# A change to a kernel

A Trainium2 kernel in raw Bass. Each change is traced through the code before it is run; then its result is given, and at the end why.

## The inputs

From the reference program:

~~~python
D_MODEL = 2048
BATCH = 1
SEQ = 256
DEPTH = 1
D_CONV = 512
N_CONV_GROUPS = 4
D_ATT = 1024
N_HEADS = 8
HEAD_DIM = 128
D_CFM = 512
N_CFM_GROUPS = 4
D_MIX = D_CONV + D_ATT + D_CFM
D_IN = 3 * D_CONV + 3 * D_ATT + 2 * D_CFM
SHORT_CONV_W = 3
CFM_CONV_W = 31
MOBA_BLOCK = 256
MOBA_TOPK = 3
Q_CHUNK = 64
N_GROUPS = 4
EXPERTS_PER_GROUP = 8
N_EXPERTS = N_GROUPS * EXPERTS_PER_GROUP
TOPK_IN_GROUP = 2
D_EXPERT = 512
ROW_BLOCK = 128
EPS = 1e-6
NEG = -1e30
kernel_name = 'hymba_parallel_conv_moba_conformer_hmoe'
_drawn_inputs = setup_inputs
def setup_inputs(seed: int = 0) -> dict:
    key = jax.random.key(seed)
    ks = jax.random.split(key, 20)
    L, D = DEPTH, D_MODEL
    def nrm(k, shape, scale):
        return jax.random.normal(k, shape, jnp.float32) * scale
    return {
        'x': nrm(ks[0], (BATCH, SEQ, D), 1.0),
        'norm1_g': 1.0 + nrm(ks[1], (L, D), 0.01),
        'w_in': nrm(ks[2], (L, D, D_IN), D ** -0.5),
        'conv_a_w': nrm(ks[3], (L, SHORT_CONV_W, D_CONV), SHORT_CONV_W ** -0.5),
        'conv_c_w': nrm(ks[4], (L, CFM_CONV_W, D_CFM), CFM_CONV_W ** -0.5),
        'conv_c_b': nrm(ks[5], (L, D_CFM), 0.01),
        'ln_c_g': 1.0 + nrm(ks[6], (L, D_CFM), 0.01),
        'ln_c_b': nrm(ks[7], (L, D_CFM), 0.01),
        'w_out': nrm(ks[8], (L, D_MIX, D), D_MIX ** -0.5),
        'norm2_g': 1.0 + nrm(ks[9], (L, D), 0.01),
        'router_g_w': nrm(ks[10], (L, D, N_GROUPS), D ** -0.5),
        'router_g_b': nrm(ks[11], (L, N_GROUPS), 0.01),
        'router_e_w': nrm(ks[12], (L, D, N_EXPERTS), D ** -0.5),
        'router_e_b': nrm(ks[13], (L, N_EXPERTS), 0.01),
        'w_gate': nrm(ks[14], (L, N_EXPERTS, D, D_EXPERT), D ** -0.5),
        'w_up': nrm(ks[15], (L, N_EXPERTS, D, D_EXPERT), D ** -0.5),
        'w_down': nrm(ks[16], (L, N_EXPERTS, D_EXPERT, D), D_EXPERT ** -0.5),
        'final_g': 1.0 + nrm(ks[17], (D,), 0.01),
    }
def setup_inputs(seed=0):
    import zlib
    import numpy as np
    out = dict(_drawn_inputs(seed))
    spreads = {}
    factors = {'norm1_g': 2.909,
     'conv_c_b': 3.441,
     'ln_c_g': 14.004,
     'ln_c_b': 49.054,
     'norm2_g': 3.218,
     'router_g_b': 8.883,
     'router_e_b': 19.693,
     'final_g': 180.779}
    for name, (base, spread) in spreads.items():
        noise = np.random.default_rng([zlib.crc32(name.encode()), seed]).standard_normal(out[name].shape)
        drawn = base * np.exp(spread * noise) if base else spread * noise
        out[name] = __import__('jax').numpy.asarray(drawn.astype(out[name].dtype))
    for name, factor in factors.items():
        out[name] = (out[name] * factor).astype(out[name].dtype)
    return out
~~~

## The kernel

This version passes the check below. Parts that the changes do not touch are left out, as marked.

~~~python
from contextlib import ExitStack
import concourse.bass as bass
from concourse import mybir
ALU = mybir.AluOpType
ACT = mybir.ActivationFunctionType
AX = mybir.AxisListType
F32 = mybir.dt.float32
F32R = mybir.dt.float32r
BF16 = mybir.dt.bfloat16
I32 = mybir.dt.int32
U32 = mybir.dt.uint32
P = 128
S = 256
T = S // P
D = 2048
C = D // P
NB = 512
# ... lines 18 to 24 left out
W_ROWS = 64
OVER = SLOTS // W_ROWS - 1
HD = D // 2
EPS = 1e-6
STAGES = 4
CM = C // STAGES
PARTS = 3
CW = C * NB // STAGES
# ... lines 33 to 40 left out
BLOCKS = D // NB
PIECES = 6
RING = 9
EARLY = 7
FIRST_LOADS = EARLY + 1
# ... lines 46 to 51 left out
PIECE = C * NB // 2
PART = PIECE // 2
# ... lines 54 to 63 left out
R_LG, R_LB = R_CB + 1, R_CB + 2
N_PAR = R_LB + 1
def hybrid_moe_program(nc, a, out):
    with ExitStack() as ctx:
        def sb(name, shape, dt=F32):
            return ctx.enter_context(nc.sbuf_tensor(name, shape, dt))
        def sem(name):
            return ctx.enter_context(nc.semaphore(name))
        x_tok = sb("x_tok", [P, T, D])
        with ExitStack() as early:
            bias_d = early.enter_context(nc.sbuf_tensor("bias_d", [P, 3 * P], F32))
            rstdT = early.enter_context(nc.sbuf_tensor("rstdT", [P, S], F32))
            parT = early.enter_context(nc.sbuf_tensor("parT", [P, J, N_PAR], F32))
# ... lines 77 to 84 left out
        with ExitStack() as early:
            h_both = early.enter_context(nc.sbuf_tensor("h_both", [P, C * 2 * S], F32R))
            stage = [early.enter_context(nc.sbuf_tensor(f"stage{m}", [P, CW], F32)) for m in range(STAGES)]
            w_hi = [early.enter_context(nc.sbuf_tensor(f"w_hi{i}", [P, CW], F32R)) for i in range(PARTS)]
            w_lo = [early.enter_context(nc.sbuf_tensor(f"w_lo{i}", [P, CW], F32R)) for i in range(PARTS)]
# ... lines 90 to 102 left out
        def u3(at, a_, b_, pat="p (a b) -> p a b"):
            return zone_u[:, at:at + a_ * b_].rearrange(pat, a=a_)
        hT_hi, hT_lo = (h_both[:, :].rearrange("p (c z s) -> p z c s", c=C, z=2)[:, z] for z in range(2))
        h_tok = u3(0, T, D)
        h_tok_c = zone_u[:, 0:T * D].rearrange("p (t k c) -> p t c k", t=T, c=C)
        x_tok_c = x_tok[:, :, :].rearrange("p t (k c) -> p t c k", c=C)
        x_split = x_parts[:, :].rearrange("p (q z t c k) -> p z t q c k", q=QUARTERS, z=2, t=T, c=CM)
        par = zone_u[0:N_PAR, T * D:T * D + NB]
        rg = zone_u[:, T * D + NB:T * D + NB + C * GROUPS]
        re = zone_u[:, T * D + 2 * NB:T * D + 2 * NB + C * E]
# ... lines 113 to 128 left out
        y_rows = sb("y_rows", [P, HD])
        ident = sb("ident", [P, P])
        warm = sb("warm", [1, 1])
        ones = sb("ones", [P, P])
        before = sb("before", [P, P])
        g1 = sb("g1", [P, C])
# ... lines 135 to 144 left out
        sq_parts = sb("sq_parts", [P, T, BLOCKS])
# ... lines 146 to 155 left out
        sq_final = sb("sq_final", [P, T, D // NB])
# ... lines 157 to 168 left out
        final_w = ring[FINAL_SLOT][:, 0:D]
        sorted_rows = sb("sorted_rows", [P, (C + 1) * SLOTS])
        x_sorted = sorted_rows[:, 0:C * SLOTS].rearrange("p (c n) -> p c n", c=C)
        x_sorted_pad = sorted_rows[:, C * SLOTS:C * SLOTS + P]
        lent_piece = sorted_rows[:, PIECE:2 * PIECE]
        yT_hi, yT_lo = (z[:, :].rearrange("p (c s) -> p c s", c=C) for z in (y_hi, y_lo))
        def x_of(z, t, c):
# ... lines 176 to 181 stand in the diff
        x_loaded = [[sem(f"x_loaded{t}_{h}") for h in range(2)] for t in range(T)]
        w_early = sem("w_early")
# ... lines 184 to 189 stand in the diff
        router_loaded = sem("router_loaded")
        w_loaded = [sem(f"w_loaded{m}") for m in range(STAGES)]
        hi_made = sem("hi_made")
        lo_made = sem("lo_made")
        used = sem("used")
        consts = sem("consts")
        pads = sem("pads")
# ... lines 197 to 218 left out
        sum_sq = sem("sum_sq")
        sq_made = sem("sq_made")
        warm_set = sem("warm_set")
        mean_sq = sem("mean_sq")
        root = sem("root")
        h_ready = sem("h_ready")
        turned = sem("turned")
        short_tap = sem("short_tap")
        turned_dve = sem("turned_dve")
        turned_act = sem("turned_act")
# ... lines 229 to 291 left out
        SS, MS, RT_, RSTD = col(0, 2), col(2, 2), col(4, 2), col(6, 2)
        NMAX, ESUM, ERCP, MAX = (small[:, 8 * i:8 * i + 8] for i in range(1, 5))
# ... lines 294 to 308 left out
        def expert_pieces(e):
            gate, up, down = (a[n][0][bass.ds(e, 1)].rearrange("e (p x) n -> p (e x n)", p=P)
                              for n in ("w_gate", "w_up", "w_down"))
            half = [slice(h * PIECE, (h + 1) * PIECE) for h in range(2)]
            return [w[:, at] for at in half for w in (gate, up)] + [down[:, at] for at in half]
        HALF = (slice(0, PART), slice(PART, PIECE))
        def piece_at(e, k):
# ... lines 316 to 319 left out
            turn, at = divmod(n - FIRST_LOADS, RING)
# ... lines 321 to 324 left out
        def load(sp, b, chunks, first=0):
            for m, src in list(enumerate(chunks))[first:]:
                if not (isinstance(b, int) and b == 0):
                    sp.wait_ge(lo_made, chunk(4 * b + (m - 4)))
# ... lines 329 to 331 left out
                sp.dma_start(dst, src).then_inc(w_loaded[m], 16)
        def split_hi(act, b, br, m):
            act.wait_ge(w_loaded[m], b * 16 + 16)
            if not (isinstance(b, int) and 4 * b + m < PARTS):
                act.wait_ge(used, chunk(4 * b + (m - PARTS)))
            nc.scalar.activation(w_hi[(br + m) % PARTS][:, :], stage[m][:, :], ACT.Copy).then_inc(hi_made, 1)
        def split_lo(dve, b, br, m):
            i = (br + m) % PARTS
            dve.wait_ge(hi_made, chunk(4 * b + m))
            nc.vector.tensor_tensor(w_lo[i][:, :], stage[m][:, :], w_hi[i][:, :].bitcast(F32),
                                    ALU.subtract).then_inc(lo_made, 1)
# ... lines 343 to 351 left out
        def _(sp):
            for t in range(T):
                for h in range(2):
                    at = slice(h * HD, (h + 1) * HD)
                    sp.dma_start(x_tok[:, t, at], a["x"][0, t * P:(t + 1) * P, at]).then_inc(x_loaded[t][h], 16)
            sp.dma_start(g1[:, :], a["norm1_g"][0].rearrange("(p c) -> p c", c=C)).then_inc(g1_loaded, 16)
            chunks = columns(w_in, FIRST_BLOCKS[0])
            for c in range(0, CM, 2):
                sp.dma_start(stage[0][:, c * NB:(c + 2) * NB].rearrange("p (c n) -> p c n", c=2),
                             chunks[0][:, c:c + 2, :]).then_inc(w_loaded[0] if c else w_early, 16)
# ... lines 362 to 390 left out
            sp.wait_ge(lo_made, chunk(LAST_OUT + 1))
            load_piece(slot_of(0, up_last), first[up_last])
            sp.wait_ge(lo_made, chunk(LAST_OUT + 3))
# ... lines 394 to 416 left out
            for h in range(2):
                sp.wait_ge(sorted_done, CM * (h + 1))
# ... lines 419 to 422 left out
            for h in range(2):
                sp.wait_ge(sorted_done, CM * (h + 3))
# ... lines 425 to 472 left out
            sp.dma_start(final_w, a["final_g"].rearrange("(o d) -> o d", o=1).broadcast_to([P, D])).then_inc(fg_loaded, 16)
# ... lines 474 to 481 left out
            for i, (t, at) in enumerate(FINAL_PARTS):
                sp.wait_ge(fin_ready, i + 1)
                sp.dma_start(out[t * P:(t + 1) * P, at], x_tok[:, t, at]).then_inc(stored, 16)
            sp.wait_ge(stored, 16 * len(FINAL_PARTS))
        @block.gpsimd
        def _(pool):
            step = [0]
            def link(ins):
                step[0] += 1
                ins.then_inc(pool_step, 1)
                pool.wait_ge(pool_step, step[0])
            pool.memset(warm[:, :], 1.0).then_inc(warm_set, 1)
            pool.memset(ones[:, :], 1.0).then_inc(consts, 1)
            link(pool.memset(ident[:, :], 0.0))
            pool.affine_select(out=ident[:, :], in_=ident[:, :], compare_op=ALU.not_equal, fill=1.0,
# ... lines 497 to 499 left out
            link(pool.iota(bias_d[:, P:3 * P], pattern=[[1, 2 * P]], base=-P, channel_multiplier=-1,
# ... lines 501 to 505 left out
            link(pool.memset(before[:, :], 1.0))
# ... lines 507 to 510 left out
            link(pool.tensor_copy(before_b[:, :], before[:, :]))
            pool.tensor_tensor(from_b[:, :], ones_b[:, :], before_b[:, :], ALU.subtract).then_inc(consts, 1)
            pool.iota(ramp[:, :], pattern=[[-1, E]], base=E, channel_multiplier=0,
                      allow_small_or_imprecise_dtypes=True).then_inc(consts, 1)
            pool.iota(iota_win[:, :], pattern=[[0, 2], [1, W_ROWS]], base=0, channel_multiplier=0,
                      allow_small_or_imprecise_dtypes=True)
            pool.iota(grp_of[:, :], pattern=[[1, GROUPS], [0, PER_GROUP]], base=0, channel_multiplier=0,
                      allow_small_or_imprecise_dtypes=True).then_inc(consts, 1)
# ... lines 519 to 524 stand in the diff
            pool.tensor_tensor(rw[:, :, 0:GROUPS], rg.rearrange("p (c g) -> p c g", c=C),
                               scale.broadcast_to([P, C, GROUPS]), ALU.mult).then_inc(rw_ready, 1)
            pool.tensor_tensor(rw[:, :, GW:], re.rearrange("p (c g) -> p c g", c=C),
                               scale.broadcast_to([P, C, E]), ALU.mult).then_inc(rw_ready, 1)
            pool.wait_ge(rw_ready, RW_STEPS)
            pool.wait_ge(turned, C // 2)
            pool.wait_ge(par_turned, 1)
# ... lines 532 to 534 left out
        def _(act):
            step = [0]
            def link(ins):
                step[0] += 1
                ins.then_inc(act_step, 1)
                act.wait_ge(act_step, step[0])
            act.wait_ge(warm_set, 1)
            nc.scalar.activation(warm[:, :], warm[:, :], ACT.Sqrt).then_inc(warm_set, 1)
# ... lines 543 to 549 stand in the diff
                act.wait_ge(mean_sq, t + 1)
                nc.scalar.activation(RT_[:, t:t + 1], MS[:, t:t + 1], ACT.Sqrt).then_inc(root, 1)
            def first_chunk_hi(c):
                at = slice(c * NB, (c + 1) * NB)
# ... lines 554 to 576 stand in the diff
            def split_block(b, br, between):
                split_hi(act, b, br, 0)
                split_hi(act, b, br, 1)
                between()
                split_hi(act, b, br, 2)
                split_hi(act, b, br, 3)
            def nothing():
                pass
            def a_out():
                act.wait_ge(pads, 2)
                act.wait_ge(used, chunk(3))
                for j in range(J):
                    nc.scalar.activation(hcT[:, j, TAPS_C - 1:HCW], bank[j][:, S:], ACT.Copy).then_inc(proj_act, 1)
            def gate_out():
                act.wait_ge(used, chunk(7))
                for j in range(J):
                    nc.scalar.activation(tmpT[:, j, :], bank[4 + j][:, S:], ACT.Copy).then_inc(proj_act, 1)
# ... lines 594 to 596 left out
            def cg_out():
                act.wait_ge(used, chunk(11))
                for j in range(J):
                    nc.scalar.activation(zT[:, j, TAPS_A - 1:ZC], bank[j][:, S:], ACT.Copy).then_inc(proj_act, 1)
            def xv_out():
                act.wait_ge(used, chunk(15))
                for j in range(J):
                    nc.scalar.activation(xvT[:, j, :], bank[4 + j][:, S:], ACT.Copy).then_inc(proj_act, 1)
            for b, out_of_former in enumerate((a_out, gate_out, cg_out, xv_out), 1):
                split_block(b, b % 3, out_of_former)
            for m in range(PARTS):
                split_hi(act, N_FIRST, N_FIRST % 3, m)
            act.wait_ge(used, chunk(19))
            for j in range(J):
                nc.scalar.activation(bgT[:, j, :], bank[j][:, S:], ACT.Copy).then_inc(proj_act, 1)
            for j in range(J):
                act.wait_ge(y_f32, j + 1)
                nc.scalar.activation(yT_hi[:, j, :], tmpT[:, j, :], ACT.Copy).then_inc(y_hi_made, 1)
            for f in range(N_HALVES):
                b0, g = f * 3 + N_FIRST, f * HALF_HEADS
                kb, vb, nb = (N_FIRST + 1) % 3, (N_FIRST + 2) % 3, N_FIRST % 3
                split_hi(act, b0, nb, 3)
                split_hi(act, b0 + 1, kb, 0)
                split_hi(act, b0 + 1, kb, 1)
                act.wait_ge(used, chunk(4 * b0 + 3))
                for j in range(J):
                    nc.scalar.activation(qT[:, j, :], bank[4 + j][:, S:], ACT.Copy, scale=float(P) ** -0.5).then_inc(proj_act, 1)
                split_hi(act, b0 + 1, kb, 2)
                split_hi(act, b0 + 1, kb, 3)
                split_hi(act, b0 + 2, vb, 0)
                split_hi(act, b0 + 2, vb, 1)
                act.wait_ge(used, chunk(4 * b0 + 7))
                for j in range(J):
                    nc.scalar.activation(kT[:, j, :], bank[j][:, S:], ACT.Copy).then_inc(proj_act, 1)
                split_hi(act, b0 + 2, vb, 2)
# ... lines 632 to 635 left out
                split_hi(act, b0 + 2, vb, 3)
                for h in range(HALF_HEADS):
                    act.wait_ge(neg_max, g + (h + 1))
                    for lo, hi, i in ((0, P, 2 * h), (P, 3 * P, 2 * h + 1)):
                        nc.scalar.activation(logits[:, h, lo:hi], logits[:, h, lo:hi], ACT.Exp, bias=NMAX[:, i:i + 1],
                                             accum_out=ESUM[:, i:i + 1]).then_inc(exps, 1)
                split_hi(act, b0 + 3, nb, 0)
# ... lines 643 to 645 left out
                split_hi(act, b0 + 3, nb, 1)
                act.wait_ge(used, chunk(4 * b0 + 11))
                for t in range(T):
                    nc.scalar.activation(v_tok[:, t, :], bank[4 + t][:, :], ACT.Copy).then_inc(proj_act, 1)
                for h in range(HALF_HEADS):
                    act.wait_ge(probs_turned, g + (h + 1))
                    nc.scalar.activation(logits[:, h, :], bank[TURN_BANK[h]][:, 0:SOFT], ACT.Copy).then_inc(probsT_ready, 1)
                for h in range(HALF_HEADS):
                    act.wait_ge(att_out, g + (h + 1))
                    nc.scalar.activation(yT_hi[:, bass.ds(g + (J + h), 1), :].rearrange("p a s -> p (a s)"),
                                         bank[OUT_BANK[h]][:, 0:S], ACT.Copy).then_inc(y_hi_made, 1)
                split_hi(act, b0 + 3, nb, 2)
            for j in range(J):
                act.wait_ge(ln_scaled, j + 1)
                nc.scalar.activation(cvT[:, j, :], cvT[:, j, :], ACT.Silu, bias=parT[:, j, R_LB:R_LB + 1],
                                     scale=parT[:, j, R_LG:R_LG + 1]).then_inc(ln_out, 1)
            for j in range(J):
                act.wait_ge(ln_out, j + 1)
                nc.scalar.activation(yT_hi[:, 3 * J + j, :], cvT[:, j, :], ACT.Copy).then_inc(y_hi_made, 1)
            split_hi(act, OUT_BLOCK0, OUT_BLOCK0 % 3, 3)
            nc.scalar.activation(warm[:, :], warm[:, :], ACT.Sqrt)
            def squares(b, t):
# ... lines 668 to 670 left out
                nc.scalar.activation(sq_out[t], x_tok[:, t, b * NB:(b + 1) * NB],
                                     ACT.Square, accum_out=sq_parts[:, t, b:b + 1]).then_inc(sq_made, 1)
            def rows_hi(b, t):
                act.wait_ge(mixed_added, T * b + t + 1)
                nc.scalar.activation(x_block(0, t, b), x_rows(t, b), ACT.Copy).then_inc(x_hi_made, 1)
            def turned_out(b):
                act.wait_ge(x_turned, T * b + 1)
                nc.scalar.activation(xT[:, 0, :], bank[4][:, :], ACT.Copy).then_inc(xT_act, 1)
# ... lines 679 to 685 left out
            def root_of_tile(t):
                act.wait_ge(mean_sq, T + t + 1)
                nc.scalar.activation(RT_[:, t:t + 1], MS[:, t:t + 1], ACT.Sqrt).then_inc(root, 1)
# ... lines 689 to 693 left out
            nc.scalar.activation(xT[:, 1, 0:NB // 2], bank[5][:, 0:NB // 2], ACT.Copy).then_inc(xT_half, 1)
# ... lines 695 to 697 left out
            for t in range(T):
                nc.scalar.activation(gexp[:, t, :], lg[:, t, 0:GW], ACT.Exp, bias=NEG_GM[:, t:t + 1],
                                     accum_out=GSUM[:, t:t + 1]).then_inc(gates_exp, 1)
# ... lines 701 to 703 left out
            def window(t):
                first = act.value_load(start_i[0:1, bass.ds(t, 1)], min_val=0, max_val=SLOTS)
                nc.scalar.activation(win, x_sorted_from(first), ACT.Copy).then_inc(win_ready, 1)
            def silu_rows(t, at=IN_BANK):
                act.wait_ge(root_made, t + 1)
                act.wait_ge(in_used, QUARTERS * t + QUARTERS)
                nc.scalar.activation(silu_g[:, :], bank[at][0:W_ROWS, :], ACT.Silu,
                                     scale=root_row[0:W_ROWS, :]).then_inc(silu_done, 1)
            def turned_rows(t):
# ... lines 713 to 715 left out
                nc.scalar.activation(gatesT[:, :], bank[4][:, 0:T * P], ACT.Copy).then_inc(gatesT_ready, 1)
                act.wait_ge(down_used, J * t + J)
                nc.scalar.activation(y_rows[:, 0:NB], bank[4][:, :], ACT.Copy).then_inc(y_act, 1)
# ... lines 719 to 722 left out
            def sort_out(c):
                act.wait_ge(sorted_done, c + 1)
                nc.scalar.activation(x_sorted[:, c, :], bank[SORT_BANK[c % len(SORT_BANK)]][:, :], ACT.Copy,
                                     scale=g2[:, c:c + 1]).then_inc(sorted_act, 1)
# ... lines 727 to 746 left out
            def final_squares(t, i):
                n = BACK_ORDER[i]
                act.wait_ge(returned, RETURNS * (E - 1) + RETURNS // 2 + t * (D // NB) + i + 1)
                nc.scalar.activation(zone_u[:, (4 * t + n) * NB:(4 * t + n + 1) * NB], x_tok[:, t, n * NB:(n + 1) * NB],
                                     ACT.Square, accum_out=sq_final[:, t, n:n + 1]).then_inc(fin_squared, 1)
            def final_root(t):
                act.wait_ge(fin_ms, t + 1)
                nc.scalar.activation(RT_[:, t:t + 1], MS[:, t:t + 1], ACT.Sqrt).then_inc(fin_root, 1)
            for n in range(D // NB):
                final_squares(0, n)
            for n in range(D // NB):
# ... lines 758 to 761 left out
        @block.vector
        def _(dve):
            step = [0]
            def link(ins):
                step[0] += 1
                ins.then_inc(dve_step, 1)
# ... lines 768 to 796 stand in the diff
            first_chunk_lo(1)
            dve.wait_ge(hi_made, 1)
# ... lines 799 to 807 stand in the diff
            dve.wait_ge(par_turned, 1)
            V.tensor_copy(parT[:, :, :], bank[7][:, 0:J * N_PAR].rearrange("p (j n) -> p j n", j=J)).then_inc(par_ready, 1)
            def split_block(b, br, between=None):
                for m in range(STAGES):
                    split_lo(dve, b, br, m)
                    if between is not None:
                        between(m)
            def summed(n, j, at, former, scale=1.0):
                dve.wait_ge(proj_act, former + j + 1)
                V.scalar_tensor_tensor(at, bank[4 * (n % 2) + j][:, 0:S], scale, at, ALU.mult, ALU.add).then_inc(proj_sum, 1)
# ... lines 818 to 821 left out
            def gated(m):
# ... lines 823 to 833 left out
                for j in range(J):
                    V.tensor_scalar(cvT[:, j, :], hcT[:, j, 0:S], parT[:, j, R_WC:R_WC + 1],
                                    parT[:, j, R_CB:R_CB + 1], ALU.mult, ALU.add).then_inc(conv_tap, 1)
            def taps(first, last):
                with dve.Fori(first, last) as i:
                    for j in range(J):
                        dve.wait_ge(conv_tap, i * J + (j + 1 - J))
                        V.scalar_tensor_tensor(cvT[:, j, :], hcT[:, j, bass.ds(i, S)], parT[:, j, bass.ds(i + R_WC, 1)],
                                               cvT[:, j, :], ALU.mult, ALU.add).then_inc(conv_tap, 1)
# ... lines 843 to 851 left out
            def xv_out(m):
                if m == 1:
# ... lines 854 to 860 left out
                    for i in range(TAPS_A):
                        for j in range(J):
# ... lines 863 to 865 left out
                            else:
                                dve.wait_ge(short_tap, (i - 1) * J + j + 1)
                                ins = V.scalar_tensor_tensor(tmpT[:, j, :], zT[:, j, i:i + S], w, tmpT[:, j, :],
                                                             ALU.mult, ALU.add)
                            ins.then_inc(short_tap, 1)
            split_block(4, 1, xv_out)
            for m in range(PARTS):
                split_lo(dve, N_FIRST, N_FIRST % 3, m)
# ... lines 874 to 879 left out
            for j in range(J):
                dve.wait_ge(y_hi_made, j + 1)
                V.tensor_tensor(yT_lo[:, j, :], tmpT[:, j, :], yT_hi[:, j, :].bitcast(F32), ALU.subtract).then_inc(ya_ready, 1)
# ... lines 883 to 886 left out
            for f in range(N_HALVES):
# ... lines 888 to 892 left out
                for i, n in enumerate(BETWEEN):
                    if i >= 1:
                        split_lo(dve, b0 + (0 if i == 1 else 1), nb if i == 1 else kb, 3 if i == 1 else i - 2)
# ... lines 896 to 903 left out
                def biased(h):
                    dve.wait_ge(scores, g + (h + 1))
                    att(V.scalar_tensor_tensor(logits[:, h, :], bias_d[:, :], 0.5 ** (h + 1),
                                               bank[SCORE_BANK[h]][:, 0:SOFT], ALU.mult, ALU.add), 2 * h + 1)
                    V.tensor_reduce(MAX[:, 2 * h:2 * h + 1], logits[:, h, 0:P], AX.X, ALU.max)
                    att(V.tensor_reduce(MAX[:, 2 * h + 1:2 * h + 2], logits[:, h, P:SOFT], AX.X, ALU.max), 2 * h + 2)
                    V.tensor_scalar(NMAX[:, 2 * h:2 * h + 2], MAX[:, 2 * h:2 * h + 2], -1.0, None, ALU.mult).then_inc(neg_max, 1)
                def normalised(h):
                    dve.wait_ge(exps, f * (2 * HALF_HEADS) + (2 * h + 2))
                    att(V.reciprocal(ERCP[:, 2 * h:2 * h + 2], ESUM[:, 2 * h:2 * h + 2]), 2 * HALF_HEADS + h + 1)
# ... lines 914 to 916 left out
                split_lo(dve, b0 + 2, vb, 0)
                split_lo(dve, b0 + 2, vb, 1)
                for j in range(J):
                    summed(0, j, kT[:, j, :], pa + J)
                if f == N_HALVES - 1:
                    dve.wait_ge(ln_mean, 1)
                    for j in range(J):
                        V.scalar_tensor_tensor(cvT[:, j, :], bank[MEAN_BANK][:, 0:S], -1.0 / NB, cvT[:, j, :], ALU.mult,
                                               ALU.add).then_inc(ln_centred, 1)
                biased(0)
                biased(1)
                split_lo(dve, b0 + 2, vb, 2)
                if f == N_HALVES - 1:
                    dve.wait_ge(ln_var, 1)
                    V.tensor_scalar(rstdT[:, :], bank[VAR_BANK][:, 0:S], 1.0 / NB, EPS, ALU.mult, ALU.add).then_inc(ln_eps, 1)
                biased(2)
                biased(3)
                split_lo(dve, b0 + 2, vb, 3)
# ... lines 935 to 937 left out
                split_lo(dve, b0 + 3, nb, 0)
                split_lo(dve, b0 + 3, nb, 1)
                if f == N_HALVES - 1:
                    dve.wait_ge(ln_root, 1)
                    link(V.reciprocal(rstdT[:, :], rstdT[:, :]))
                    for j in range(J):
                        V.tensor_tensor(cvT[:, j, :], cvT[:, j, :], rstdT[:, :], ALU.mult).then_inc(ln_scaled, 1)
                for h in range(HALF_HEADS):
                    dve.wait_ge(y_hi_made, g + (J + h + 1))
                    at = bass.ds(g + (J + h), 1)
                    V.tensor_tensor(yT_lo[:, at, :].rearrange("p a s -> p (a s)"), bank[OUT_BANK[h]][:, 0:S],
                                    yT_hi[:, at, :].bitcast(F32).rearrange("p a s -> p (a s)"),
                                    ALU.subtract).then_inc(att_copied, 1)
                split_lo(dve, b0 + 3, nb, 2)
            for j in range(J):
                dve.wait_ge(y_hi_made, J + N_HEADS + j + 1)
                V.tensor_tensor(yT_lo[:, 3 * J + j, :], cvT[:, j, :], yT_hi[:, 3 * J + j, :].bitcast(F32),
                                ALU.subtract).then_inc(yc_ready, 1)
            split_lo(dve, OUT_BLOCK0, OUT_BLOCK0 % 3, 3)
            def add_tile(b, t):
                at = x_tok[:, t, b * NB:(b + 1) * NB]
                V.tensor_tensor(at, at, bank[MIXED_BANK[b % 2] + t][:, :], ALU.add).then_inc(mixed_added, 1)
# ... lines 960 to 966 left out
            def rows_lo(b, t):
                dve.wait_ge(x_hi_made, T * b + t + 1)
                V.tensor_tensor(x_block(1, t, b), x_rows(t, b), x_block(0, t, b).bitcast(F32),
                                ALU.subtract).then_inc(x_lo_made, 1)
# ... lines 971 to 986 left out
            def after(n):
                dve.wait_ge(route_step, n)
            LAST = BLOCKS - 1
            def mean_of_tile(t):
                after(did(V.tensor_reduce(SS[:, t:t + 1], sq_parts[:, t, :], AX.X, ALU.add)))
                V.tensor_scalar(MS[:, t:t + 1], SS[:, t:t + 1], 1.0 / D, EPS, ALU.mult, ALU.add).then_inc(mean_sq, 1)
            def root_of_tile(t):
# ... lines 994 to 1000 stand in the diff
            def group_max(t):
                return did(V.max(gmax[:, t, :], lg[:, t, 0:GW]))
            def group_index(t):
                return did(V.max_index(gidx[:, t, :], gmax[:, t, :], lg[:, t, 0:GW]))
            def other_group(t):
                return did(V.tensor_tensor(masked[:, t, :], grp_of[:, :], gidx[:, t, 0:1].broadcast_to([P, E]), ALU.not_equal))
            def mask_others(t):
                return did(V.scalar_tensor_tensor(masked[:, t, :], masked[:, t, :], MASKED, lg[:, t, GW:], ALU.mult, ALU.add))
# ... lines 1009 to 1020 left out
            last = x_tok[:, 0, LAST * NB:]
            after(did(V.scalar_tensor_tensor(sq_out[0], last, 1.0, last, ALU.mult, ALU.mult, accum_out=sq_parts[:, 0, LAST:])))
# ... lines 1023 to 1068 left out
            V.tensor_tensor(DIFF, emax[:, :, 1], emax[:, :, 0], ALU.subtract).then_inc(gates_in, 1)
            after(chosen)
            for t in range(T):
                dve.wait_ge(places_done, t + 1)
                for k in range(2):
                    n[t] = did(V.scalar_tensor_tensor(mine[:, k, t, :], iota_row[:, 0:E], choice(t, k), bank[4 + t][:, 0:E],
                                                      ALU.is_equal, ALU.mult, accum_out=SLOT[:, k * T + t:k * T + t + 1]))
# ... lines 1076 to 1078 left out
                V.scalar_tensor_tensor(pick[:, t, :], iota_row[:, :], SLOT[:, T + t:T + t + 1],
                                       pick[:, t, :].bitcast(F32), ALU.is_equal, ALU.add).then_inc(pick_ready, 1)
# ... lines 1081 to 1093 left out
            V.tensor_tensor(counts[:, 0:E], s33[:, 1:E + 1], s33[:, 0:E], ALU.subtract)
# ... lines 1095 to 1135 left out
            def made_roots(t):
                dve.wait_ge(gates_turned, t + 1)
                V.tensor_reduce(root_row[:, :], bank[4][:, 0:T * P], AX.X, ALU.add).then_inc(root_made, 1)
            def return_rows(t, h, banks):
                for i, n in enumerate(BACK_ORDER):
                    dve.wait_ge(scattered, RETURNS * t + (4 * h + i + 1))
                    at = x_tok[:, h, n * NB:(n + 1) * NB]
                    V.scalar_tensor_tensor(at, bank[banks[n]][:, :], gate_of[:, h, bass.ds(t, 1)], at, ALU.mult,
                                           ALU.add).then_inc(returned, 1)
# ... lines 1145 to 1155 left out
            def upper_rows(t):
# ... lines 1157 to 1159 left out
                V.tensor_copy(y_rows[:, NB:HD], bank[5][:, :]).then_inc(y_dve, 1)
# ... lines 1161 to 1165 left out
            a1 = did(V.tensor_scalar(SHARE2, Q2, 1.0, None, ALU.add))
# ... lines 1167 to 1169 left out
            a1 = did(V.reciprocal(SHARE1, SHARE2))
            after(a1)
            a1 = did(V.tensor_tensor(SHARE1, SHARE1, RT_, ALU.mult))
# ... lines 1173 to 1177 left out
            link(V.tensor_copy(start, starts[:, 0:E]))
# ... lines 1179 to 1214 left out
            with dve.If(flag > 0):
                mask, now, kept = crowd_mask[:, :], crowd_now[:, :, :], crowd_kept[:, :]
                for i in range(OVER):
# ... lines 1218 to 1220 left out
                    crowd_link(V.tensor_reduce(kept, now, AX.X, ALU.add))
                    V.tensor_scalar(rank[:, :, E + i], kept, starts[:, E + i:E + i + 1], None, ALU.subtract)
                    crowd_link(V.tensor_tensor(now, gate_of[:, :, 0:E], every, ALU.mult))
                    crowd_link(V.tensor_reduce(gate_of[:, :, E + i], now, AX.X, ALU.add))
                    crowd_link(V.tensor_tensor(now, root_of[:, :, 0:E], every, ALU.mult))
                    crowd_link(V.tensor_reduce(root_of[:, :, E + i], now, AX.X, ALU.add))
# ... lines 1227 to 1234 left out
            def final_mean(t):
                dve.wait_ge(fin_squared, (D // NB) * (t + 1))
                link(V.tensor_reduce(SS[:, t:t + 1], sq_final[:, t, :], AX.X, ALU.add))
                V.tensor_scalar(MS[:, t:t + 1], SS[:, t:t + 1], 1.0 / D, EPS, ALU.mult, ALU.add).then_inc(fin_ms, 1)
            final_mean(0)
            for i, (t, at) in enumerate(FINAL_PARTS):
                if i == 1:
                    final_mean(1)
                if at.start == 0:
                    dve.wait_ge(fin_root, t + 1)
                    link(V.reciprocal(RSTD[:, t:t + 1], RT_[:, t:t + 1]))
                V.scalar_tensor_tensor(x_tok[:, t, at], x_tok[:, t, at], RSTD[:, t:t + 1], final_w[:, at],
                                       ALU.mult, ALU.mult).then_inc(fin_ready, 1)
        @block.tensor
        def _(pe):
            M = nc.tensor
            def keep(n):
                for i in range(n):
                    M.matmul(bank[0][:, 0:P], ones_b[:, :], before_b[:, :], start=True, stop=True)
# ... lines 1254 to 1263 stand in the diff
            keep(KEEP_START)
            pe.wait_ge(h_ready, 1)
            turn(range(4), 0)
# ... lines 1267 to 1274 stand in the diff
                pe.wait_ge(turned_dve, C)
                for j in range(J):
                    ins = M.transpose(bank[7][:, j * N_PAR:(j + 1) * N_PAR], par[:, j * P:(j + 1) * P], ident[0:N_PAR, 0:N_PAR])
                ins.then_inc(par_turned, 1)
            def parts(b, br, m):
                pe.wait_ge(lo_made, chunk(4 * b + m))
                i = (br + m) % PARTS
                return w_hi[i][:, :], w_lo[i][:, :]
            def products(dst, pairs, start, stop):
                for i, (stationary, moving) in enumerate(pairs):
                    ins = M.matmul(dst, stationary, moving, start=start and i == 0, stop=stop and i == 2)
                return ins
            def channel_pair(dst, hi, lo, c, i, j):
                at = slice(i * NB + j * P, i * NB + (j + 1) * P)
                both = h_both[:, c * 2 * S:(c + 1) * 2 * S]
                if c < C - 1:
                    M.matmul(dst[:, :], hi[:, at], both, start=(c == 0), stop=False)
                    return M.matmul(dst[:, 0:S], lo[:, at], hT_hi[:, c, :], start=False, stop=False)
                M.matmul(dst[:, 0:S], lo[:, at], hT_hi[:, c, :], start=False, stop=False)
                return M.matmul(dst[:, :], hi[:, at], both, start=False, stop=True)
            def channels(b, br, banks, before_chunk=None):
                for m in range(STAGES):
# ... lines 1297 to 1299 left out
                    for j in range(J):
                        for i in range(CM):
                            ins = channel_pair(banks[j], hi, lo, m * CM + i, i, j)
                    ins.then_inc(used, 1)
            def rows(b, br, banks, left_hi, left_lo, before_chunk=None, by_tile=None):
                for m in range(STAGES):
# ... lines 1306 to 1308 left out
                    if by_tile is None or m < STAGES - 1:
                        order = [(i, t) for i in range(CM) for t in range(T)]
                    else:
                        order = [(i, t) for t in range(T) for i in range(CM)]
                    for i, t in order:
                        c, at, tt = m * CM + i, slice(i * NB, (i + 1) * NB), slice(t * P, (t + 1) * P)
                        ins = products(banks[t][:, :], ((left_hi[:, c, tt], hi[:, at]), (left_hi[:, c, tt], lo[:, at]),
                                                        (left_lo[:, c, tt], hi[:, at])), c == 0, c == C - 1)
                        if by_tile is not None and m == STAGES - 1:
                            by_tile(i, t, ins)
# ... lines 1319 to 1325 stand in the diff
                if m == STAGES - 1:
                    turn_params()
                for i in range(CM):
# ... lines 1329 to 1339 stand in the diff
                    pe.wait_ge(par_ready, 1)
                if b in (2, 3, 4):
                    pe.wait_ge(proj_sum, J * (b - 1))
                channels(b, b % 3, bank[4 * (b % 2):4 * (b % 2) + 4])
            pe.wait_ge(proj_sum, 4 * J)
            for f in range(N_HALVES):
                b0, g, pa = f * 3 + N_FIRST, f * HALF_HEADS, f * (2 * J + T) + N_FIRST * J
# ... lines 1347 to 1351 left out
                def convolved_mean(m):
# ... lines 1353 to 1355 left out
                    for j in range(J):
                        pe.wait_ge(conv_tap, (TAPS_C - 1) * J + j + 1)
                        ins = M.matmul(bank[MEAN_BANK][:, 0:S], ones[:, :], cvT[:, j, :], start=(j == 0), stop=(j == J - 1))
                    ins.then_inc(ln_mean, 1)
                channels(b0 + 1, (N_FIRST + 1) % 3, bank[0:4], convolved_mean)
                def all_scores(m):
# ... lines 1362 to 1368 left out
                    for h in range(HALF_HEADS):
                        dst = bank[SCORE_BANK[h]]
                        M.matmul(dst[:, 0:P], qT[:, h, 0:P], kT[:, h, 0:P], start=True, stop=True)
                        M.matmul(dst[:, P:SOFT], qT[:, h, P:S], kT[:, h, :], start=True, stop=True).then_inc(scores, 1)
                    if f == N_HALVES - 1:
                        for j in range(J):
                            pe.wait_ge(ln_square, j + 1)
                            ins = M.matmul(bank[VAR_BANK][:, 0:S], ones[:, :], sqT[:, j, :], start=(j == 0), stop=(j == J - 1))
                        ins.then_inc(ln_var, 1)
                rows(b0 + 2, (N_FIRST + 2) % 3, bank[4:6], hT_hi, hT_lo, all_scores)
                if f == N_HALVES - 1:
                    pe.wait_ge(ln_eps, 1)
                for h in range(HALF_HEADS):
                    pe.wait_ge(probs_ready, g + (h + 1))
                    for i in range(3):
                        ins = M.transpose(bank[TURN_BANK[h]][:, i * P:(i + 1) * P], logits[:, h, i * P:(i + 1) * P], ident[:, :])
                    ins.then_inc(probs_turned, 1)
                pe.wait_ge(proj_act, pa + (2 * J + T))
                for h in range(HALF_HEADS):
                    pe.wait_ge(probsT_ready, g + (h + 1))
                    dst, hd = bank[OUT_BANK[h]], slice(h * P, (h + 1) * P)
                    M.matmul(dst[:, 0:P], v_tok[:, 0, hd], logits[:, h, 0:P], start=True, stop=True)
                    M.matmul(dst[:, P:S], v_tok[:, 0, hd], logits[:, h, P:2 * P], start=True, stop=False)
                    M.matmul(dst[:, P:S], v_tok[:, 1, hd], logits[:, h, 2 * P:SOFT], start=False, stop=True).then_inc(att_out, 1)
# ... lines 1393 to 1401 left out
            def turn_tile(b, t):
                x_j = x_tok[:, t, b * NB:(b + 1) * NB].rearrange("p (k j) -> p j k", j=J)
                pe.wait_ge(mixed_added, T * b + t + 1)
                for j in range(J):
                    other = b == BLOCKS - 1 and t == T - 1 and j >= 2
                    ins = M.transpose(bank[4 if other else 4 + t][:, j * P:(j + 1) * P], x_j[:, j, :], ident[:, :])
# ... lines 1408 to 1410 left out
            def score_tile(b, t):
# ... lines 1412 to 1416 left out
                for j in range(J):
                    if b == BLOCKS - 1 and t == T - 1 and j == 2:
                        pe.wait_ge(xT_dve, b + 1)
                    ins = M.matmul(bank[6 + t][:, 0:RW], xT[:, t, j * P:(j + 1) * P], rw[:, b * J + j, :],
                                   start=(b == 0 and j == 0), stop=(b == BLOCKS - 1 and j == J - 1))
                ins.then_inc(scored, 1)
            def first_tile_out(i, t, ins):
                if t == 0 and i == CM - 1:
# ... lines 1425 to 1485 left out
            def gate_up(t, q, gate, up, rows_of, into=IN_BANK, part=range(C // QUARTERS)):
                half, dst = (q % 2) * PART, bank[into]
# ... lines 1488 to 1550 left out
            def first_expert(q):
                pe.wait_ge(sorted_dve, CM // 2 * (q + 1))
                pe.wait_ge(sorted_act, CM // 2 * (q + 1))
# ... lines 1554 to 1674 left out
~~~

## The check

Each version is built for the chip and then run in the instruction-level simulator with its race detector on. The run must end, and the outputs must be finite and agree with the reference within bounds. A version can fail by a data race, a semaphore race, a deadlock, NaN or inf, wrong values, a read of memory that it has not written, or a refusal by the build. The simulator fills memory that was never written with NaN and refuses most reads of bytes that still belong to an earlier tile.

## Change 1, to the kernel above

~~~diff
--- before.py
+++ after.py
@@ -176,6 +176,9 @@
             return x_split[:, z, t, c // CM, c % CM, :]
         def x_block(z, t, b):
             return x_split[:, z, t, :, :, b * NB // C:(b + 1) * NB // C]
+        def turned_in(c):
+            at, half = (4 + c % 2, c // 2) if c < CM else (4 + c // 2 % 4, c % 2)
+            return bank[at][:, half * S:(half + 1) * S]
         def x_rows(t, b):
             return x_tok[:, t, b * NB:(b + 1) * NB].rearrange("p (k q c) -> p q c k", q=QUARTERS, c=CM)
         bank = [ctx.enter_context(nc.psum_tensor(f"bank{i}", [P, NB], F32)) for i in range(8)]
@@ -184,6 +187,9 @@
         first_hi = sem("first_hi")
         first_lo = sem("first_lo")
         rstd_made = sem("rstd_made")
+        second_hi = sem("second_hi")
+        second_lo = sem("second_lo")
+        h_rest = sem("h_rest")
         h_quarter = [sem(f"h_quarter{q}") for q in range(2)]
         par_loaded = sem("par_loaded")
         g1_loaded = sem("g1_loaded")
@@ -519,6 +525,13 @@
             pool.iota(iota_row[:, :], pattern=[[1, SLOTS]], base=0, channel_multiplier=0,
                       allow_small_or_imprecise_dtypes=True).then_inc(consts, 1)
             link(pool.memset(rw[:, :, GROUPS:GW], 0.0))
+            def scaled_rest(t, cs):
+                return pool.tensor_scalar(h_tok_c[:, t, cs, :], x_tok_c[:, t, cs, :], RSTD[:, t:t + 1], None, ALU.mult)
+            pool.wait_ge(rstd_made, 1)
+            scaled_rest(0, slice(2 * CM, C)).then_inc(h_rest, 1)
+            pool.wait_ge(rstd_made, 2)
+            scaled_rest(1, slice(CM, 2 * CM)).then_inc(h_quarter[1], 1)
+            scaled_rest(1, slice(2 * CM, C)).then_inc(h_rest, 1)
             pool.wait_ge(router_loaded, ROUTER_LOADS)
             pool.memset(rbias[:, GROUPS:GW], MASKED)
             scale = g2r[:, :, :].rearrange("p b j -> p (b j)").unsqueeze(2)
@@ -543,7 +556,7 @@
             act.wait_ge(warm_set, 2)
             for t in range(T):
                 for h in range(2):
-                    at = slice(h * HD, (h + 1) * HD)
+                    at = slice(h * HD, D - NB if t and h else (h + 1) * HD)
                     act.wait_ge(x_loaded[t][h], 16)
                     nc.scalar.activation(h_tok[:, t, at], x_tok[:, t, at], ACT.Square,
                                          accum_out=sq_parts[:, t, h:h + 1]).then_inc(sum_sq, 1)
@@ -554,23 +567,24 @@
                 nc.scalar.activation(w_hi[0][:, at], stage[0][:, at], ACT.Copy).then_inc(first_hi, 1)
             def turned_hi(ks):
                 for k in ks:
-                    act.wait_ge(turned, k + 1)
-                    for i in range(2):
-                        nc.scalar.activation(hT_hi[:, 2 * k + i, :], bank[4 + k % 4][:, i * S:(i + 1) * S], ACT.Copy,
-                                             scale=g1[:, 2 * k + i:2 * k + i + 1]).then_inc(turned_act, 1)
+                    act.wait_ge(turned, max(k + 1, 2))
+                    for c in (2 * k, 2 * k + 1):
+                        if k == 1:
+                            act.wait_ge(turned_dve, c - 1)
+                        nc.scalar.activation(hT_hi[:, c, :], turned_in(c), ACT.Copy, scale=g1[:, c:c + 1]).then_inc(turned_act, 1)
             act.wait_ge(w_early, 16)
             first_chunk_hi(0)
-            act.wait_ge(rstd_made, 1)
-            nc.scalar.activation(h_tok_c[:, T - 1, CM:2 * CM, :], x_tok_c[:, T - 1, CM:2 * CM, :], ACT.Copy,
-                                 scale=RSTD[:, T - 1:T]).then_inc(h_quarter[1], 1)
             act.wait_ge(g1_loaded, 16)
             turned_hi(range(1))
             first_chunk_hi(1)
             act.wait_ge(w_loaded[0], 16)
             nc.scalar.activation(w_hi[0][:, 2 * NB:], stage[0][:, 2 * NB:], ACT.Copy).then_inc(hi_made, 1)
             turned_hi(range(1, 2))
-            split_hi(act, 0, 0, 1)
-            turned_hi(range(2, 4))
+            act.wait_ge(w_loaded[1], 16)
+            for h in range(2):
+                at = slice(h * 2 * NB, (h + 1) * 2 * NB)
+                nc.scalar.activation(w_hi[1][:, at], stage[1][:, at], ACT.Copy).then_inc(hi_made if h else second_hi, 1)
+                turned_hi(range(2 + h, 3 + h))
             split_hi(act, 0, 0, 2)
             turned_hi(range(4, C // 2))
             split_hi(act, 0, 0, 3)
@@ -768,29 +782,34 @@
                 dve.wait_ge(dve_step, step[0])
             V = nc.vector
             dve.sem_inc(att_copied, HALF_HEADS)
-            for t in range(T):
-                dve.wait_ge(sum_sq, 2 * t + 2)
-                link(V.tensor_tensor(SS[:, t:t + 1], sq_parts[:, t, 0:1], sq_parts[:, t, 1:2], ALU.add))
-                V.tensor_scalar(MS[:, t:t + 1], SS[:, t:t + 1], 1.0 / D, EPS, ALU.mult, ALU.add).then_inc(mean_sq, 1)
-                dve.wait_ge(root, t + 1)
-                if t == 0:
-                    link(V.reciprocal(RSTD[:, t:t + 1], RT_[:, t:t + 1]))
-                    V.tensor_scalar(h_tok[:, t, :], x_tok[:, t, :], RSTD[:, t:t + 1], None, ALU.mult).then_inc(h_ready, 1)
-            def scaled(cs):
-                return V.tensor_scalar(h_tok_c[:, T - 1, cs, :], x_tok_c[:, T - 1, cs, :], RSTD[:, T - 1:T], None, ALU.mult)
+            dve.wait_ge(sum_sq, 2)
+            link(V.tensor_tensor(SS[:, 0:1], sq_parts[:, 0, 0:1], sq_parts[:, 0, 1:2], ALU.add))
+            V.tensor_scalar(MS[:, 0:1], SS[:, 0:1], 1.0 / D, EPS, ALU.mult, ALU.add).then_inc(mean_sq, 1)
+            dve.wait_ge(root, 1)
+            V.reciprocal(RSTD[:, 0:1], RT_[:, 0:1]).then_inc(rstd_made, 1)
+            dve.wait_ge(rstd_made, 1)
+            def scaled(t, cs):
+                return V.tensor_scalar(h_tok_c[:, t, cs, :], x_tok_c[:, t, cs, :], RSTD[:, t:t + 1], None, ALU.mult)
             def first_chunk_lo(c):
                 at = slice(c * NB, (c + 1) * NB)
                 dve.wait_ge(first_hi, c + 1)
                 V.tensor_tensor(w_lo[0][:, at], stage[0][:, at], w_hi[0][:, at].bitcast(F32), ALU.subtract).then_inc(first_lo, 1)
             def turned_lo(cs):
                 for c in cs:
-                    dve.wait_ge(turned_act, 2 * (c // 2) + 2)
-                    at = (c % 2) * S
-                    V.scalar_tensor_tensor(hT_lo[:, c, :], bank[4 + c // 2 % 4][:, at:at + S], g1[:, c:c + 1],
+                    dve.wait_ge(turned_act, c + 1 if c < CM else 2 * (c // 2) + 2)
+                    V.scalar_tensor_tensor(hT_lo[:, c, :], turned_in(c), g1[:, c:c + 1],
                                            hT_hi[:, c, :].bitcast(F32), ALU.mult, ALU.subtract).then_inc(turned_dve, 1)
-            V.reciprocal(RSTD[:, T - 1:T], RT_[:, T - 1:T]).then_inc(rstd_made, 1)
-            dve.wait_ge(rstd_made, 1)
-            scaled(slice(0, CM)).then_inc(h_quarter[0], 1)
+            scaled(0, slice(0, 2 * CM)).then_inc(h_ready, 1)
+            dve.wait_ge(x_loaded[1][1], 16)
+            V.scalar_tensor_tensor(h_tok[:, 1, D - NB:], x_tok[:, 1, D - NB:], 1.0, x_tok[:, 1, D - NB:], ALU.mult, ALU.mult,
+                                   accum_out=sq_parts[:, 1, 2:3]).then_inc(sum_sq, 1)
+            dve.wait_ge(sum_sq, 5)
+            link(V.tensor_reduce(SS[:, 1:2], sq_parts[:, 1, 0:3], AX.X, ALU.add))
+            V.tensor_scalar(MS[:, 1:2], SS[:, 1:2], 1.0 / D, EPS, ALU.mult, ALU.add).then_inc(mean_sq, 1)
+            dve.wait_ge(root, 2)
+            V.reciprocal(RSTD[:, 1:2], RT_[:, 1:2]).then_inc(rstd_made, 1)
+            dve.wait_ge(rstd_made, 2)
+            scaled(1, slice(0, CM)).then_inc(h_quarter[0], 1)
             first_chunk_lo(0)
             dve.wait_ge(g1_loaded, 16)
             turned_lo(range(2))
@@ -799,9 +818,15 @@
             V.tensor_tensor(w_lo[0][:, 2 * NB:], stage[0][:, 2 * NB:], w_hi[0][:, 2 * NB:].bitcast(F32),
                             ALU.subtract).then_inc(lo_made, 1)
             turned_lo(range(2, CM))
-            scaled(slice(2 * CM, C)).then_inc(h_ready, 1)
-            split_lo(dve, 0, 0, 1)
-            turned_lo(range(CM, 2 * CM))
+            for h in range(2):
+                at = slice(h * 2 * NB, (h + 1) * 2 * NB)
+                if h:
+                    dve.wait_ge(hi_made, 2)
+                else:
+                    dve.wait_ge(second_hi, 1)
+                V.tensor_tensor(w_lo[1][:, at], stage[1][:, at], w_hi[1][:, at].bitcast(F32),
+                                ALU.subtract).then_inc(lo_made if h else second_lo, 1)
+                turned_lo(range(CM + 2 * h, CM + 2 * h + 2))
             split_lo(dve, 0, 0, 2)
             turned_lo(range(2 * CM, C))
             split_lo(dve, 0, 0, 3)
@@ -994,7 +1019,7 @@
                 dve.wait_ge(root, T + t + 1)
                 V.reciprocal(RSTD[:, t:t + 1], RT_[:, t:t + 1]).then_inc(h_ready, 1)
             def logits_of(t):
-                dve.wait_ge(h_ready, T + t + 1)
+                dve.wait_ge(h_ready, t + 2)
                 dve.wait_ge(scored, T * LAST + t + 1)
                 return did(V.scalar_tensor_tensor(lg[:, t, :], bank[6 + t][:, 0:RW], RSTD[:, t:t + 1], rbias[:, :],
                                                   ALU.mult, ALU.add))
@@ -1254,10 +1279,9 @@
             def turn(ks, t):
                 for k in ks:
                     if k >= 4:
-                        pe.wait_ge(turned_dve, 2 * (k - 3))
-                    for i in range(2):
-                        ins = M.transpose(bank[4 + k % 4][:, i * S + t * P:i * S + (t + 1) * P],
-                                          h_tok_c[:, t, 2 * k + i, :], ident[:, :])
+                        pe.wait_ge(turned_dve, max(2 * (k - 3), CM))
+                    for c in (2 * k, 2 * k + 1):
+                        ins = M.transpose(turned_in(c)[:, t * P:(t + 1) * P], h_tok_c[:, t, c, :], ident[:, :])
                     if t == T - 1:
                         ins.then_inc(turned, 1)
             pe.wait_ge(consts, START_CONSTS)
@@ -1267,8 +1291,6 @@
             keep(KEEP_ROOT)
             pe.wait_ge(h_quarter[0], 1)
             turn(range(2), T - 1)
-            pe.wait_ge(h_quarter[1], 1)
-            turn(range(2, 4), T - 1)
             keep(KEEP_SPLIT)
             def turn_params():
                 pe.wait_ge(par_loaded, 16 * 5)
@@ -1319,7 +1341,7 @@
                     ins.then_inc(used, 1)
             for m in range(STAGES):
                 if m == 1:
-                    pe.wait_ge(h_ready, T)
+                    pe.wait_ge(h_rest, 2)
                     for k in range(4, C // 2):
                         for t in range(T):
                             turn((k,), t)
@@ -1329,11 +1351,16 @@
                     c = m * CM + i
                     if c < 2:
                         pe.wait_ge(first_lo, c + 1)
+                    elif m == 1 and i < 2:
+                        pe.wait_ge(second_lo, 1)
                     else:
                         pe.wait_ge(lo_made, chunk(m))
                     pe.wait_ge(turned_dve, c + 1)
                     for j in range(J):
                         ins = channel_pair(bank[j], w_hi[m % PARTS], w_lo[m % PARTS], c, i, j)
+                    if c == 1:
+                        pe.wait_ge(h_quarter[1], 1)
+                        turn(range(2, 4), T - 1)
                 ins.then_inc(used, 1)
             for b in range(1, N_FIRST):
                 if b == 1:
~~~

### Trace

1. Hunks in order.
 - `turned_in(c)`: new map from chunk to PSUM half-bank.
 - Semaphores `second_hi`, `second_lo`, `h_rest`.
 - Pool: three `scaled_rest` writes of `h_tok`.
 - ACT squares of token tile 1 stop at column `D - NB`.
 - ACT `turned_hi` uses the new map; the ACT quarter scaling is removed; stage 1's hi split is halved.
 - DVE prologue unrolled: extra square sum, `scaled(t, cs)`, new `turned_lo` waits, stage 1's lo split halved.
 - `logits_of` waits `t + 2`.
 - PE `turn` remapped, with a `max` in its wait.
 - PE turns of k=2,3 move behind chunk 1; `h_rest` is awaited at m == 1; `second_lo` is awaited for c=4,5.

2. Map with C=16, CM=4. c0: bank 4 half 0; c1: bank 5 half 0; c2: bank 4 half 1; c3: bank 5 half 1. From c=4: c4,5 bank 6; c6,7 bank 7; c8,9 bank 4; c10,11 bank 5; c12,13 bank 6; c14,15 bank 7. Each half is 256 fp32, inside the 2 KiB bank. PE, ACT and DVE all use the same function, so addresses agree.

3. Could ACT read a bank while PE still writes it? Banks 4 and 5 now hold k=0 and k=1 mixed. `act.wait_ge(turned, max(k + 1, 2))` makes k=0 wait for both pairs, after which PE leaves banks 4 and 5. For k=2, `turned` reaches 3 after c5, and PE then leaves bank 6 until k=6, which waits `turned_dve` 6. Closed.

4. Could ACT and DVE meet in one bank? The Trainium skill's PSUM page says two reads by different engines in one bank and quadrant collide.
 - DVE c0 (bank 4) waits `turned_act` 1, while ACT reads c1 in bank 5.
 - ACT c2 (bank 4) waits `turned_dve` 1, so c0's lo is over. ACT c3 (bank 5) waits 2, so c1's lo is over.
 - DVE c2 waits 3, with ACT in bank 5; DVE c3 waits 4, with ACT gone to bank 6.
 - DVE c4 waits `2 * (4 // 2) + 2` = 6, so both reads of bank 6 are done; ACT is then in bank 7.
 - A middle trip, c8: DVE waits 10; ACT has moved to bank 5. The last, c15: waits 16.
 No pair overlaps.

5. Reuse of banks by PE. k=4 (bank 4) waits max(2,4)=4: c0 to c3 fully consumed. k=5 (bank 5) waits 4. k=6 (bank 6) waits 6, so c4 and c5 are done. k=7 waits 8. Without the `max`, k=4 would overwrite c2; the change covers that.

6. Who writes `h_tok` before each read? PE `turn(range(4), 0)` reads tile 0, c0 to c7, after `h_ready` 1, which `scaled(0, slice(0, 2 * CM))` posts: exactly eight chunks. Tile 1: c0 to c3 by DVE with `h_quarter[0]`; c4 to c7 by Pool with `h_quarter[1]`, awaited after chunk 1. Chunks 8 to 15 of both tiles come from Pool, and `pe.wait_ge(h_rest, 2)` precedes k=4. Complete.

7. Overwrites of the squares that ACT parks in `h_tok`. Tile 0: DVE waits `sum_sq` 2 before computing RSTD; Pool waits `rstd_made` 1, so it follows through DVE. Tile 1: ACT writes columns 0 to 1023 and 1024 to 1535, and DVE writes 1536 to 2047, so they are disjoint. `dve.wait_ge(sum_sq, 5)` covers four ACT and one DVE increments before `scaled(1, ...)` and, through `rstd_made` 2, before Pool's tile 1 writes. Pool's strided chunks never share elements with DVE's or with chunks PE is reading.

8. Could `sum_sq` 2 be met by a foreign increment? DVE's own increment is issued after that wait, and ACT's first two are tile 0's halves (ACT is strict FIFO). ACT cannot reach tile 1's squares before `mean_sq` 1 either. The value 5 is the total, so order among the last ones does not matter.

9. Values: `sq_parts` is [P, 2, 4], so `[:, 1, 2:3]` exists; the reduce reads 0:3, all written and awaited. Columns 0–1023, 1024–1535 and 1536–2047 cover tile 1 once. DVE's read of `x_tok` is behind `x_loaded[1][1]`. Pool's `x_tok` reads inherit all loads through ACT and DVE.

10. RSTD: column 0 is posted as `rstd_made` 1, column 1 as 2, both on DVE and in order. Each DVE and Pool consumer waits its own count. `root_of_tile` rewrites them much later, after PE has taken `h_rest` 2 and the DVE chain has followed PE.

11. `h_ready` counts: formerly 1 and 2, then 3 and 4 from `root_of_tile`. Now 1, then 2 and 3; `logits_of` waits `t + 2` = 2, 3. The other printed users are PE's `h_ready` 1 and the replaced wait for T. Consistent in the printed lines.

12. Stage 1 halves: CW is 2048, so each half is 1024 columns, i equal to 0,1 and 2,3. ACT waits `w_loaded[1]` 16, the removed `split_hi` wait. The first half raises `second_hi`, the second raises `hi_made` to 2. DVE waits accordingly; the first half raises `second_lo`, the second raises `lo_made` to 2. PE takes c4,5 after `second_lo` and c6,7 after `lo_made` through `chunk(1)`. A reload of stage 1 waits on the later `lo_made`, behind the first half on the same DVE queue; all readers are covered.

13. Is there a wait cycle? PE c1 needs `first_lo` 2 and `turned_dve` 2. DVE's `turned_lo(range(2))` needs only ACT k=0, and `first_chunk_hi(1)` follows that on ACT. PE's `h_quarter[1]` needs only Pool and `rstd_made` 2. Then c2 and c3 need ACT k=1, whose `turned_dve` waits are 1 and 2. At m=1, k=6 needs `turned_dve` 6: DVE needs `second_hi` and ACT k=2, whose `turned` 3 was raised before m=1. k=7 needs 8: ACT's second half and k=3, with no PE work after it. Nothing loops back.

14. Is Pool legal and reachable? `pool.tensor_scalar` reads and writes SBUF with a [P, 1] scalar; no PSUM operand. Its partitions match on input and output, so the cross-core staleness the Trainium skill's GPSIMD page describes does not arise, and DVE wrote RSTD behind a semaphore. Prior Pool waits are on its own steps; the printed lines show none on DVE or PE. Three more semaphores are added; the total cannot be formed because declarations are left out.

15. Weighing: no printed access is left unordered. The riskiest is ACT's and DVE's interleaved reads of banks 4 and 5 for c0 to c3, closed by `act.wait_ge(turned_dve, c - 1)` with `turned_act` c + 1. Residual doubt lies in left-out users of `h_ready` or `sum_sq`. The forecast is that the version passes.

Verdict before the run: it passes the check (chance of passing: 86 in 100).

### Result

The version passed the check. It also gave the right result on a Trainium2 chip.

## Why change 1 passed

A near version failed with a data race:

~~~text
PsumBankConflict: PSUM bank conflict (core 0): DVE READ(bank4) and the earlier Activation READ(bank4) both use PSUM bank 4, partitions 0-31, and nothing orders them: the earlier instruction is Activation instruction #10 and engine DVE is only synchronized with Activation instructions through #9.
Prior Instruction I-561 : ACT Activation out=[dt.float32r@h_both_set+512:[[8192, 128], [1, 256]]] in=[dt.float32@bank4_set+256:[[512, 128], [1, 256]], 0, dt.float32@g1_set+1:[[16, 128], [1, 1]], 0] func=ActivationFunctionType.Copy  update:S[turned_act]++1
[cut]
~~~

From that version to this one:

~~~diff
--- before.py
+++ after.py
@@ -177,4 +177,7 @@
         def x_block(z, t, b):
             return x_split[:, z, t, :, :, b * NB // C:(b + 1) * NB // C]
+        def turned_in(c):
+            at, half = (4 + c % 2, c // 2) if c < CM else (4 + c // 2 % 4, c % 2)
+            return bank[at][:, half * S:(half + 1) * S]
         def x_rows(t, b):
             return x_tok[:, t, b * NB:(b + 1) * NB].rearrange("p (k q c) -> p q c k", q=QUARTERS, c=CM)
@@ -565,8 +568,9 @@
             def turned_hi(ks):
                 for k in ks:
-                    act.wait_ge(turned, k + 1)
-                    for i in range(2):
-                        nc.scalar.activation(hT_hi[:, 2 * k + i, :], bank[4 + k % 4][:, i * S:(i + 1) * S], ACT.Copy,
-                                             scale=g1[:, 2 * k + i:2 * k + i + 1]).then_inc(turned_act, 1)
+                    act.wait_ge(turned, max(k + 1, 2))
+                    for c in (2 * k, 2 * k + 1):
+                        if k == 1:
+                            act.wait_ge(turned_dve, c - 1)
+                        nc.scalar.activation(hT_hi[:, c, :], turned_in(c), ACT.Copy, scale=g1[:, c:c + 1]).then_inc(turned_act, 1)
             act.wait_ge(w_early, 16)
             first_chunk_hi(0)
@@ -793,7 +797,6 @@
             def turned_lo(cs):
                 for c in cs:
-                    dve.wait_ge(turned_act, c + 1)
-                    at = (c % 2) * S
-                    V.scalar_tensor_tensor(hT_lo[:, c, :], bank[4 + c // 2 % 4][:, at:at + S], g1[:, c:c + 1],
+                    dve.wait_ge(turned_act, c + 1 if c < CM else 2 * (c // 2) + 2)
+                    V.scalar_tensor_tensor(hT_lo[:, c, :], turned_in(c), g1[:, c:c + 1],
                                            hT_hi[:, c, :].bitcast(F32), ALU.mult, ALU.subtract).then_inc(turned_dve, 1)
             scaled(0, slice(0, 2 * CM)).then_inc(h_ready, 1)
@@ -1277,8 +1280,7 @@
                 for k in ks:
                     if k >= 4:
-                        pe.wait_ge(turned_dve, 2 * (k - 3))
-                    for i in range(2):
-                        ins = M.transpose(bank[4 + k % 4][:, i * S + t * P:i * S + (t + 1) * P],
-                                          h_tok_c[:, t, 2 * k + i, :], ident[:, :])
+                        pe.wait_ge(turned_dve, max(2 * (k - 3), CM))
+                    for c in (2 * k, 2 * k + 1):
+                        ins = M.transpose(turned_in(c)[:, t * P:(t + 1) * P], h_tok_c[:, t, c, :], ident[:, :])
                     if t == T - 1:
                         ins.then_inc(turned, 1)
~~~

The tightest place is the first four chunks, where ACT and DVE read the same turned banks one after the other. The near version kept both chunks of a pair in one bank (`bank[4 + k % 4]`) and let DVE go on after `turned_act` reached `c + 1`. So DVE could read chunk 0 in bank 4 while ACT read chunk 1 in the other half of bank 4. The message shows this: ACT I-561 reads `bank4_set+256` with scale `g1_set+1`, which is chunk 1, and DVE was synchronized only through the ACT instruction before it.

This version puts chunks 0 and 2 in bank 4 and chunks 1 and 3 in bank 5, through `turned_in`. DVE on chunk 0 then shares no bank with ACT on chunk 1. ACT re-enters bank 4 for chunk 2 only after `act.wait_ge(turned_dve, c - 1)` is met at 1, and bank 5 for chunk 3 at 2. From chunk 4 on, DVE waits for the whole pair, `2 * (c // 2) + 2`. PE is kept apart by `max(k + 1, 2)` on ACT's side and `max(2 * (k - 3), CM)` before a bank is reused.

The rule, that two engines' reads in one bank and quadrant collide, is stated by the message and by the Trainium skill's PSUM page.

The trace in hindsight. The forecast was right. Step 4 decided it: it took read against read as a conflict and ran chunks 0 to 3, the exact place of the near version's failure. Steps 3 and 5 closed the PE side, with waits of 2 and 4 that recount correctly. Three details are false. Step 4 says "DVE c4 waits `2 * (4 // 2) + 2` = 6, so both reads of bank 6 are done; ACT is then in bank 7", but 6 only shows that chunks 4 and 5 are read; ACT next converts the second half of stage 1 and may not be in bank 7 yet. The same holds for "with ACT gone to bank 6" at c3, where ACT next converts the first half of stage 1; in both cases ACT is still out of the bank that DVE reads. Step 5 says "Without the `max`, k=4 would overwrite c2", but PE reaches k=4 only at m == 1, after its own `pe.wait_ge(turned_dve, c + 1)` for c3 has already been met at 4, so c2 is consumed with or without the `max`. Step 13 leaves out that ACT's k=3 waits `turned` 4; PE raised it before m == 1, so no cycle follows. The pass settles, for this run, step 15's doubt about left-out users of `h_ready` and `sum_sq`.

To carry over. When a per-chunk wait between two engines that read PSUM is loosened, list which bank each engine is in at every count, two reads included, and check that chunks overlapped in time lie in different banks.
